# A change to a kernel

A Trainium2 kernel in Tile. Each change is traced through the code before it is run; then its result is given, and at the end why.

## The inputs

From the reference program:

~~~python
D_MODEL = 1024
BATCH = 1
SEQ = 512
DEPTH = 2
CHUNK = 64
Q_BLOCK = 128
RMS_EPS = 1e-6
ROPE_THETA = 500000.0
MLA_ROPE_THETA = 10000.0
MACARON_WEIGHT = 0.5
N_MOD = 9
D_FF = 2816
FOX_HEADS = 8
FOX_HD = 64
FOX_GATE_BIAS = 3.0
DSA_HEADS = 8
DSA_HD = 64
DSA_ROT = DSA_HD // 4
IDX_HEADS = 4
IDX_HD = 64
IDX_ROT = IDX_HD // 4
DSA_TOPK_MAX = 256
MLA_HEADS = 8
MLA_NOPE = 128
MLA_ROPE = 64
MLA_V = 128
MLA_Q_LORA = 384
MLA_KV_LORA = 256
MLA_DOWN = MLA_Q_LORA + MLA_KV_LORA + MLA_ROPE
HYB_SIZES = (FOX_HEADS * FOX_HD, FOX_HEADS * FOX_HD, FOX_HEADS * FOX_HD, FOX_HEADS,
             DSA_HEADS * DSA_HD, DSA_HEADS * DSA_HD, DSA_HEADS * DSA_HD,
             IDX_HEADS * IDX_HD, IDX_HEADS, IDX_HD)
HYB_IN = sum(HYB_SIZES)
HYB_OUT = FOX_HEADS * FOX_HD + DSA_HEADS * DSA_HD
N_EVEN = (DEPTH + 1) // 2
N_ODD = DEPTH // 2
D_FF_2 = 4 * D_MODEL
EPS = 1e-6
NEG_BIG = -1e30
M_HEADS = 4
M_DIM = D_MODEL // 16
M_WIDTH = M_HEADS * M_DIM
M_CONV = 4
M_CHUNK = 128
def setup_inputs(seed=0):
    out = dict(first_inputs(seed))
    for name, value in second_inputs(seed + 1).items():
        if name != "x":
            out[name + "_2"] = value
    return out
def setup_inputs(seed=0):
    import zlib
    import numpy as np
    out = dict(_drawn_inputs(seed))
    spreads = {}
    factors = {'norm_g': 5.083,
     'fox_b_f': 3.504,
     'mla_q_norm': 8.0,
     'mla_kv_norm': 8.0,
     'mlstm_norm_g_2': 8.0,
     'diff_q_norm_g_2': 7.515,
     'diff_k_norm_g_2': 7.57,
     'diff_subln_g_2': 4.37,
     'hgrn_lb_param_2': 3.283,
     'hgrn_norm_g_2': 8.0}
    for name, (base, spread) in spreads.items():
        noise = np.random.default_rng([zlib.crc32(name.encode()), seed]).standard_normal(out[name].shape)
        drawn = base * np.exp(spread * noise) if base else spread * noise
        out[name] = __import__('jax').numpy.asarray(drawn.astype(out[name].dtype))
    for name, factor in factors.items():
        out[name] = (out[name] * factor).astype(out[name].dtype)
    return out
~~~

## The kernel

This version passes the check below. Parts that the changes do not touch are left out, as marked.

~~~python
import math
from collections import deque
from contextlib import ExitStack
import numpy as np
import concourse.bass as bass
import concourse.tile as tile
from concourse import mybir
from concourse._compat import with_exitstack
F32 = mybir.dt.float32
F32R = mybir.dt.float32r
BF16 = mybir.dt.bfloat16
I32 = mybir.dt.int32
# ... lines 13 to 17 left out
P = 128
S = 512
D = 1024
KD = D // P
NT = S // P
HALF = S // 2
FF = 2816
FF2 = 4096
EPS = 1e-6
# ... lines 27 to 52 left out
def _consts():
# ... lines 54 to 60 left out
    def rot(half):
# ... lines 62 to 82 left out
    return cols, keep, np.ascontiguousarray(np.concatenate(parts, axis=1))
# ... lines 84 to 89 left out
        for hi, lo, k0, kn, n in self.parts:
# ... lines 91 to 95 left out
        for hi, lo, k0, kn, n in self.parts:
# ... lines 97 to 101 left out
class Kern:
# ... lines 103 to 108 left out
        self.wp = pool("wp")
        self.np_ = pool("np")
        self.up = pool("up")
        self.ps = pool("ps", space=PSUM)
# ... lines 113 to 119 left out
        self.live = deque()
        self.slots_used = 0
        self.mod = {}
    def nm(self, s="t"):
        self.uid += 1
        return f"{s}_{self.uid}"
    def pa(self, tag="a"):
        return self.ps.tile([P, 512], F32, tag=tag, name=self.nm("ps" + tag), bufs={"a": 5, "t": 2, "o": 1}[tag])
# ... lines 128 to 131 left out
    def act(self, out, in_, func, **k):
        i = None
        want = TABLE.get(func)
        if want is not None and want != self.table:
            i = self.nc.scalar.preload_act_table_set(want).ins
            for n in self.users:
                self.after(i, n)
            self.table, self.users, self.loader = want, [], i.name
        a = self.nc.scalar.activation(out, in_, func, **k)
        if want is not None:
            self.after(a.ins, self.loader)
            self.users.append(a.ins.name)
        return a
# ... lines 145 to 147 left out
    def add_w(self, key, src, kn, n, pieces=None, gap=False):
# ... lines 149 to 160 left out
    def add_ada(self, i, j, parts=range(8)):
        a = self.A["ada_w"][i, :, j * D:(j + 1) * D].rearrange("(p k) n -> p k n", k=KD)
        for q in parts:
            g, k = q // 4, q % 4 * 2
            self.plan.append(dict(kind="ada", i=i, j=j, g=g, k=k, kn=2, n=512,
                                  src=[(0, 2, 0, a[:, k:k + 2, g * 512:(g + 1) * 512])]))
    def add_rows(self, key, n, blocks):
        ids = [len(self.plan)]
        self.plan.append(dict(kind="w", key=key, k0=0, kn=2 * len(blocks), n=n, src=[
            (2 * b, 2, 0, a.rearrange("(k p) n -> p k n", p=P)) for b, a in enumerate(blocks)]))
# ... lines 171 to 175 left out
            raw = self.wp.tile([P, PART], F32, tag="raw", name=self.nm("raw"), bufs=RAW_BUFS)
# ... lines 177 to 191 left out
        raw = e["raw"]
        m = e["kn"] * e["n"]
        if e["kind"] == "w":
            hi = self.wp.tile([P, PART], F32R, tag="hi", name=self.nm("hi"), bufs=W_BUFS)
# ... lines 196 to 239 left out
    def mm(self, out, l, r, start, stop):
        self.nc.tensor.matmul(out, l, r, start=start, stop=stop)
    def mm3(self, out, L, R, start, stop):
        self.mm(out, L[0], R[0], start, False)
        self.mm(out, L[0], R[1], False, False)
        self.mm(out, L[1], R[0], False, stop)
    def tr(self, out, in_):
        p = in_.shape[0]
        self.nc.tensor.transpose(out, in_, self.ident[:p, :p])
    def c(self, name):
        o, n = COLS[name]
        return self.cst[:, o:o + n]
    def ada_done(self, i, j, g, acc, row=False):
        nc = self.nc
        def fin():
            h = slice(g * 4, g * 4 + 4)
            r = self.mods[:, i * 9 + j, h]
            pt = self.pa("t")
            if row:
                v = self.wp.tile([P, 512], F32, tag="ada", name=self.nm("ada"), bufs=2)
                self.act(v[0:1], acc[0:1], AF.Copy)
                for k in range(4):
                    self.mm(pt[:, k:k + 1], v[0:1, k * P:(k + 1) * P], self.c("ones")[0:1, 0:1], True, True)
                s = pt[:, 0:4]
            else:
                for k in range(4):
                    self.tr(pt[:, k * P:(k + 1) * P], acc[:, k * P:(k + 1) * P])
                nc.vector.tensor_reduce(r, pt.rearrange("p (a b) -> p a b", b=P), op=ALU.add, axis=AX.X)
                s = r
            nc.vector.tensor_tensor(r, s, self.adab(i * 9 + j)[:, h], op=ALU.add)
            if j % 3 == 1:
                nc.vector.scalar_tensor_tensor(r, r, 1.0, self.ng[:, i * 3 + j // 3, h], op0=ALU.add, op1=ALU.mult)
# ... lines 272 to 275 left out
        self.pend.append(fin)
# ... lines 277 to 283 left out
    def norm_begin(self, A, B=None, F=None, pool=None):
        return dict(A=A, B=B, F=F, r={}, acc={}, acc2={}, n={0: 0, 1: 0}, pool=pool, pe=self.pa("o") if pool else None)
    def norm_sq(self, N, j, half):
        src = self.hT[:, j, half * HALF:(half + 1) * HALF]
        N["n"][half] += 1
        if N["pe"] is not None:
            sq = N["pool"].tile([P, HALF], F32, tag="nsq", name=self.nm("nsq"), bufs=4)
            if j % 2:
                self.nc.vector.tensor_tensor(sq, src, src, op=ALU.mult)
            else:
                self.act(sq, src, AF.Square)
            self.mm(N["pe"][:, half * HALF:(half + 1) * HALF], self.c("ones"), sq, j == 0, j == KD - 1)
            return
        with self.tc.high_priority():
            for acc, scale in ((N["acc"], None), (N["acc2"], N["F"])):
                if acc is N["acc2"] and scale is None:
                    continue
                k = {} if scale is None else dict(scale=scale[:, j:j + 1])
                if half not in acc:
                    acc[half] = self.np_.tile([P, HALF], F32, tag="nacc", name=self.nm("nacc"), bufs=4)
                    self.act(acc[half], src, AF.Square, **k)
                else:
# ... lines 306 to 320 stand in the diff
    def norm_fin(self, N, half, js=range(KD)):
        with self.tc.high_priority():
            self.norm_fin_(N, half, js)
    def norm_fin_(self, N, half, js):
        nc = self.nc
        assert N["n"][half] == KD
        sl = slice(half * HALF, (half + 1) * HALF)
# ... lines 328 to 330 left out
        nt = lambda tag: pool.tile([P, HALF], F32, tag=tag, name=self.nm(tag), bufs=nb if tag == "nv" else 2)
        if N["pe"] is not None:
            ps = N["pe"][:, sl]
        else:
            ps = self.pa("o")
            self.mm(ps[:, :HALF], self.c("ones"), N["acc"][half], True, True)
        new = half not in N["r"]
        r = N["r"][half] = nt("rstd") if new else N["r"][half]
# ... lines 339 to 351 stand in the diff
            v = nt("nv")
            nc.vector.scalar_tensor_tensor(v, src, a, r, op0=ALU.mult, op1=ALU.mult)
            hi, lo = self.uh[:, j, sl], self.ul[:, j, sl]
            if N["B"] is not None:
                b = N["B"][:, j:j + 1]
                self.act(hi, v, AF.Identity, bias=b)
                nc.vector.scalar_tensor_tensor(lo, v, b, hi.bitcast(F32), op0=ALU.add, op1=ALU.subtract)
            else:
                self.act(hi, v, AF.Copy)
                nc.vector.tensor_tensor(lo, v, hi.bitcast(F32), op=ALU.subtract)
        if N["F"] is not None:
            r1 = nt("rstd")
            self.rstd(ps[:, :HALF], D, nt("nv"), r1, nt("nv"))
            for j in range(KD):
                src = self.hT[:, j, sl]
                nc.vector.scalar_tensor_tensor(src, src, N["F"][:, j:j + 1], r1, op0=ALU.mult, op1=ALU.mult)
    def u(self, k, t0=0, t1=S):
        return self.uh[:, k, t0:t1], self.ul[:, k, t0:t1]
    def resid(self, ps, j, t0, t1, G):
        h = self.hT[:, j, t0:t1]
        if G is None:
            self.nc.vector.tensor_tensor(h, ps, h, op=ALU.add)
        else:
            self.nc.vector.scalar_tensor_tensor(h, ps, G[:, j:j + 1], h, op0=ALU.mult, op1=ALU.add)
    def proj(self, ps, w, c0, M, t0=0, t1=S, ks=range(KD)):
        for k in ks:
            self.mm3(ps[:M, t0:t1], w.at(k, c0, c0 + M), self.u(k, t0, t1), k == 0, k == KD - 1)
    def proj_tok(self, ps, w, n, t):
        for k in range(KD):
# ... lines 381 to 387 stand in the diff
                         k == 0, k == nk - 1)
            j = c * 2 + dc
            self.resid(ps[:, t0:t1], j, t0, t1, G)
            if last and N is not None:
                for half in range(2):
                    if t0 <= half * HALF and (half + 1) * HALF <= t1:
                        self.norm_sq(N, j, half)
            self.tick()
        if not last:
            for c in range(4):
                w = self.get(key + (c,))
                for dc in range(2):
                    yield lambda w=w, c=c, dc=dc: run(w, c, dc, 0, S)
# ... lines 401 to 403 left out
        for c in range(late[0]):
            w = self.get(key + (c,))
            for dc in range(2):
                yield lambda w=w, c=c, dc=dc: run(w, c, dc, 0, S)
            yield lambda c=c: self.rel(key + (c,))
        ws = {}
        for half in range(2):
            for c in late:
                if half == 0:
                    ws[c] = self.get(key + (c,))
                for dc in range(2):
                    yield lambda c=c, dc=dc, half=half: run(ws[c], c, dc, half * HALF, (half + 1) * HALF)
# ... lines 416 to 419 left out
    def plan_ffn(self, i, jj, ada=()):
        A = self.A
        ada = [(a, k) for a in ada for k in range(KD)]
        st = dict(key=0, done=0)
# ... lines 424 to 449 left out
    def run_ffn(self, i, jj, N, first=None):
        nc, tc = self.nc, self.tc
        with tc.tile_pool(name=self.nm("ffn"), bufs=1) as ph:
# ... lines 453 to 509 left out
    def run_mlp(self, l, N):
        nc, tc = self.nc, self.tc
        with tc.tile_pool(name=self.nm("mlp"), bufs=1) as ph:
            acts = {}
            def epi(f, pu):
                s = ph.tile([P, S], F32, tag="s", name=self.nm("s"), bufs=2)
                self.act(s, pu, AF.Relu)
                a = ph.tile([P, S], F32, tag="a", name=self.nm("a"), bufs=2)
                nc.vector.scalar_tensor_tensor(a, pu, 0.0, s, op0=ALU.max, op1=ALU.mult)
                hi = ph.tile([P, S], F32R, tag="ah", name=self.nm("ah"), bufs=11)
                lo = ph.tile([P, S], F32R, tag="al", name=self.nm("al"), bufs=11)
                self.act(hi, a, AF.Copy)
                nc.vector.tensor_tensor(lo, a, hi.bitcast(F32), op=ALU.subtract)
                acts[f] = (hi, lo)
            def unit(n):
                w = self.get(("up", l, n))
                if n == 0:
                    pss = [self.pa("a") for _ in range(2)]
                    for half in range(2):
                        for fc in range(2):
                            self.proj(pss[fc], w, fc * P, P, half * HALF, (half + 1) * HALF)
# ... lines 531 to 550 left out
    def rope_tables(self, ph, pos, inv):
        nc = self.nc
        C, Sn = self.ropeC, self.ropeS
        t = [ph.tile([P, S], F32, tag=f"rt{i}", name=self.nm("rt")) for i in range(2)]
# ... lines 555 to 557 left out
        nc.vector.tensor_scalar(n, ang, 1.0 / (2 * math.pi), magic, op0=ALU.mult, op1=ALU.add)
        nc.vector.tensor_scalar(n, n, -magic, None, op0=ALU.add)
        two_pi = 2 * math.pi
        rest = two_pi
        for bits in (8, 8, 8, None):
# ... lines 563 to 568 left out
            nc.vector.scalar_tensor_tensor(ang, n, -cst, ang, op0=ALU.mult, op1=ALU.add)
        lim = 3.1415925
        nc.vector.tensor_scalar(ang, ang, lim, -lim, op0=ALU.min, op1=ALU.max)
        self.act(Sn, ang, AF.Sin)
        self.act(n, ang, AF.Sin, scale=0.5)
        self.act(n, n, AF.Square)
        nc.vector.tensor_scalar(C, n, -2.0, 1.0, op0=ALU.mult, op1=ALU.add)
# ... lines 576 to 586 stand in the diff
        j = 0
        for i, f in enumerate(main):
            f()
            want = (i + 1) * m // n if n else m
            while j < want:
# ... lines 592 to 598 left out
    def transposes(self, e, PT, i):
        pt = self.pa("t")
        for j in range(i + 1):
            self.tr(pt[:, j * P:(j + 1) * P], e[:, j * P:(j + 1) * P])
        self.act(PT[:, 0:i + 1, i * P:(i + 1) * P],
                                  pt[:, :(i + 1) * P].rearrange("p (a b) -> p a b", b=P), AF.Copy)
    def pv(self, out, v, PT):
        for j in range(NT):
            self.mm(out[:, j * P:], v(j), PT[:, j, j * P:], j == 0, j == NT - 1)
    def head_steps(self, T, soft, v, outrows, after, pb=2, getpt=None):
        st = {}
        def s_(i):
            st["e", i] = soft(i)
        def t_(i):
            if i == 0:
                st["PT"] = getpt() if getpt else T("PT", pb, F32, (P, NT, S))
# ... lines 615 to 618 left out
        return [lambda i=i: s_(i) for i in range(NT)], [lambda i=i: t_(i) for i in range(NT)], v_
    def pipeline(self, heads):
        out, prev = [], None
        for s, t, v in heads:
            if prev is None:
                out += [s[0], s[1], s[2], t[0], s[3], t[1]]
            else:
                pt, pv = prev
                out += [s[0], pt[2], s[1], pt[3], pv, s[2], t[0], s[3], t[1]]
            prev = (t, v)
        t, v = prev
        out += [t[2], t[3], v]
        return out
    def softmax(self, T, src, n, scale=1.0):
        nc = self.nc
        m = T("mx", 4, F32, (P, 1))
        nc.vector.tensor_reduce(m, src, op=ALU.max, axis=AX.X, negate=True)
        if scale != 1.0:
            nc.vector.tensor_scalar(m, m, scale, None, op0=ALU.mult)
        e, sm, rc = T("e", 4), T("sm_", 4, F32, (P, 1)), T("rc", 4, F32, (P, 1))
        self.act(e[:, :n], src, AF.Exp, bias=m, scale=scale, accum_out=sm)
        nc.vector.reciprocal(rc, sm)
        return e, rc
    def split_ps(self, T, ps, tag, bufs, out=None):
        hi, lo = out or (T(tag + "h", bufs, F32R), T(tag + "l", bufs, F32R))
        self.act(hi, ps, AF.Copy)
        self.nc.vector.tensor_tensor(lo, ps, hi.bitcast(F32), op=ALU.subtract)
# ... lines 646 to 672 left out
        for half in range(2):
# ... lines 674 to 698 left out
    def run_hybrid(self, N):
# ... lines 700 to 702 left out
        with tc.tile_pool(name="hyb", bufs=1) as ph:
# ... lines 704 to 723 left out
            pt = self.pa("t")
# ... lines 725 to 794 left out
            def dsa_soft(h):
                def soft(i):
# ... lines 797 to 800 left out
                    if i == 0:
                        self.mm(ps[:, :n], self.identb, self.chunkb, False, True)
                        src = ps[:, :n]
                    else:
                        L = T("L", 2)
                        nc.vector.tensor_tensor(L[:, :n], ps[:, :n], M[:, i, :n], op=ALU.add)
                        src = L[:, :n]
# ... lines 808 to 811 left out
            def heads(p, soft, v, base):
                res = []
                for hh in range(2):
# ... lines 815 to 822 left out
                    res.append(self.head_steps(T, soft(h), lambda j, h=h: v[:, j, h * 64:(h + 1) * 64], rows, after, 1))
                return self.pipeline(res)
# ... lines 825 to 827 left out
            def dq(p):
                def f(ps):
                    qk["dqs", p] = T("rs", 1)
                    self.act(qk["dqs", p], ps, AF.Copy, scale=0.125)
                    qk["dq", p] = T("q", 2)
                return self.chunk_group(("dq", p), f)
            def dk(p):
                def f(ps):
                    qk["dks", p] = T("rs2", 1)
                    self.act(qk["dks", p], ps, AF.Copy)
# ... lines 838 to 840 left out
            for p in range(4):
# ... lines 842 to 844 left out
                else:
# ... lines 846 to 852 left out
                    dvt["v"] = T("dv", 1, F32, (P, NT, 512))
# ... lines 854 to 868 left out
    def wo_tile(self, key, c, act, G):
        w = self.get(key + (c,))
        for dc in range(2):
            ps = self.pa("t")
            for k in range(4):
                hi, lo = act(k)
                self.mm3(ps, w.at(k, dc * P, (dc + 1) * P), (hi, lo), k == 0, k == 3)
            self.resid(ps, c * 2 + dc, 0, S, G)
            self.tick()
        self.rel(key + (c,))
    def softplus_neg(self, T, x, t, dst):
        nc = self.nc
        n = x.shape[0]
        w, r = T("ra")[:n], T("rb")[:n]
        self.act(t, x, AF.Abs)
# ... lines 884 to 890 stand in the diff
        self.act(t, x, AF.Relu, scale=-1.0)
        nc.vector.tensor_tensor(dst, dst, t, op=ALU.add)
    def plan_mla(self):
        A = self.A
        wd, uq, ukv, wo = A["mla_w_down"][0], A["mla_w_uq"][0], A["mla_w_ukv"][0], A["mla_w_out"][0]
# ... lines 896 to 908 left out
    def run_mla(self, N):
        nc, tc = self.nc, self.tc
        G = self.modv(1, 5)
        with tc.tile_pool(name="mla", bufs=1) as ph:
            T = lambda tag, bufs=1, dt=F32, shape=(P, S): ph.tile(list(shape), dt, tag=tag, name=self.nm(tag), bufs=bufs)
# ... lines 914 to 920 left out
            def take(j, ps):
                self.act(cs[j], ps, AF.Copy)
                acc = accq if j < 3 else acck
                if j in (0, 3):
                    self.act(acc, ps, AF.Square)
                else:
                    sq = T("e", 4)
                    self.act(sq, ps, AF.Square)
                    nc.vector.tensor_tensor(acc, acc, sq, op=ALU.add)
            def apply(js, acc, dim, g):
                ps = self.pa("o")
                self.mm(ps, self.c("ones"), acc, True, True)
                r = T("rb")
                self.rstd(ps, dim, T("ra"), r, T("kr"))
                for j in js:
                    v = T("e", 4)
                    nc.vector.scalar_tensor_tensor(v, cs[j], g[:, j - js[0]:j - js[0] + 1], r, op0=ALU.mult, op1=ALU.mult)
                    self.act(ch[:, j, :], v, AF.Copy)
                    nc.vector.tensor_tensor(cl[:, j, :], v, ch[:, j, :].bitcast(F32), op=ALU.subtract)
# ... lines 940 to 950 left out
            self.act(krs[:64], ps[:64], AF.Copy)
            self.act(krs[64:], ps[:64], AF.Copy)
# ... lines 953 to 1024 left out
            def heads(p):
                res = []
# ... lines 1027 to 1072 left out
    def normblk(self, T, ps, mat, dim, gain, dst):
        nc = self.nc
        sq = T("nq", 2)
        self.act(sq, ps, AF.Square)
        def two():
            p2 = self.pa("t")
            self.mm(p2, self.c(mat), sq, True, True)
            self.rstd(p2, dim, T("ra"), sq, T("rb"))
            nc.vector.scalar_tensor_tensor(dst, ps, gain, sq, op0=ALU.mult, op1=ALU.mult)
        return two
    def split_sb(self, T, y, tags):
        hi, lo = (T(t, 4 if t == "hx" else 1, F32R) for t in tags)
        self.act(hi, y, AF.Copy)
        self.nc.vector.tensor_tensor(lo, y, hi.bitcast(F32), op=ALU.subtract)
        return hi, lo
    def sigmoid(self, T, ps, dst, times_x):
# ... lines 1089 to 1091 left out
        self.act(t, t, AF.Exp, scale=-1.0)
        self.act(t, t, AF.Ln, bias=1.0)
        self.act(dst, ps, AF.Relu, scale=-1.0)
        nc.vector.tensor_tensor(t, t, dst, op=ALU.add)
        self.act(dst, t, AF.Exp, scale=-1.0)
        if times_x:
            nc.vector.tensor_tensor(dst, dst, ps, op=ALU.mult)
    def run_mix2(self, l, N):
        nc, tc = self.nc, self.tc
        with tc.tile_pool(name=f"mx{l}", bufs=1) as ph:
            T = lambda tag, bufs=1, dt=F32, shape=(P, S): ph.tile(list(shape), dt, tag=tag, name=self.nm(tag), bufs=bufs)
# ... lines 1103 to 1107 left out
            for c, ps in enumerate(pss[:2]):
                hq.append(T(f"hq{c}"))
                self.act(hq[c], ps, AF.Silu)
            for c in range(4):
                if c < 2:
                    ps = pss[2 + c]
                else:
                    w = self.get(("mk", l))
                    ps = self.pa("a")
                    self.proj(ps, w, (c % 2) * P, P)
                    if c == 3:
# ... lines 1119 to 1125 stand in the diff
                mqk.append(T(f"mqk{c}"))
                self.act(mqk[c], y, AF.Silu)
                if c >= 2:
                    nc.vector.tensor_scalar(mqk[c], mqk[c], 0.125, None, op0=ALU.mult)
                self.tick()
            hk, hB = [], []
            w = self.get(("hf", l))
            for c in range(2):
# ... lines 1134 to 1136 left out
                self.act(xs, ps, AF.Copy)
                self.act(z, xs, AF.Abs)
                self.act(z, z, AF.Exp, scale=-1.0)
                self.act(L, z, AF.Ln, bias=1.0)
# ... lines 1141 to 1143 left out
                nc.vector.tensor_tensor(z, rx, L, op=ALU.add)
                self.act(k, z, AF.Exp, scale=-1.0)
                g = z
                if l == 0:
                    self.act(xs, xs, AF.Relu, scale=-1.0)
                    nc.vector.scalar_tensor_tensor(g, xs, -1.0, L, op0=ALU.mult, op1=ALU.subtract)
                else:
                    nc.vector.tensor_scalar(k, k, self.lb1m[:, c:c + 1], None, op0=ALU.mult)
                    self.act(rx, rx, AF.Exp, scale=-1.0)
                    self.act(xs, xs, AF.Relu, scale=-1.0)
                    self.act(xs, xs, AF.Exp, scale=-1.0)
                    nc.vector.scalar_tensor_tensor(xs, rx, self.lb[:, c:c + 1], xs, op0=ALU.mult, op1=ALU.add)
                    self.act(xs, xs, AF.Ln)
                    nc.vector.tensor_tensor(g, xs, L, op=ALU.subtract)
                B = T(f"hB{c}")
                hB.append(B)
                nc.vector.tensor_tensor_scan(B, self.reset, g, 0.0, ALU.mult, ALU.add)
# ... lines 1161 to 1167 left out
            fx, sp, ig, t0 = T("e", 4)[:4], T("e", 4)[:4], T("e", 4)[:4], T("e", 4)[:4]
            self.act(fx, ps[0:4], AF.Identity, bias=self.gateb[0:4, l:l + 1])
            self.act(ig, ps[32:36], AF.Identity, bias=self.gateb[32:36, l:l + 1])
            self.softplus_neg(T, fx, t0, sp)
            nF, g, Mr = fx, ig, t0
            nc.vector.tensor_tensor_scan(nF, sp, sp, 0.0, ALU.add, ALU.max)
            nc.vector.tensor_tensor(g, ig, nF, op=ALU.add)
# ... lines 1175 to 1191 stand in the diff
            mix, po, gate = {}, {}, {}
            def ggate(x, c, silu):
                def f(ps):
                    gate[x, c] = T("gate")
                    self.sigmoid(T, ps, gate[x, c], silu)
                return self.chunk_group((x, l, c), f)
            def hgrn(c):
                st = {}
                B, q, k = hB[c], hq[c], hk[c]
                def base():
                    d = T("hx", 4)
                    self.act(d, B, AF.Exp)
# ... lines 1204 to 1207 left out
                    nc.vector.tensor_tensor(d2.rearrange("p (c m) -> p c m", m=64), B8[:, :, 63:64].to_broadcast([P, 8, 64]), B8, op=ALU.subtract)
                    self.act(d2, d2, AF.Exp)
# ... lines 1210 to 1212 left out
                    self.act(e, B8[:, :, 63], AF.Exp)
# ... lines 1214 to 1244 left out
                def tiles(a, b, sl):
                    ps = self.pa("a")
                    for t in range(NT):
                        self.mm(ps[:, t * P:(t + 1) * P], a[sl, t * P:(t + 1) * P], b[sl, t * P:(t + 1) * P], True, True)
                    return ps.rearrange("p (t c) -> p t c", c=P)
                def start_head(hh):
                    sl = slice(64 * hh, 64 * hh + 64)
                    AT = st["AT", hh] = T("PT", 2, F32, (P, NT * S))
                    nc.vector.tensor_tensor(diag(AT), tiles(k, q, sl), self.ident[:, None, :].to_broadcast([P, NT, P]), op=ALU.mult)
                    p6 = self.pa("a")
                    for t in range(NT):
                        self.mm(p6[:64, t * 64:(t + 1) * 64], st["KE"][sl, t * P:t * P + 64], st["QE"][sl, t * P + 64:(t + 1) * P], True, True)
                    self.act(diag(AT)[:64, :, 64:P], p6[:64, 0:256].rearrange("p (t c) -> p t c", c=64), AF.Copy)
                    p1 = self.pa("a")
                    Q1, Q2 = st["Q1"], st["Q2"]
                    for i in range(2):
                        self.mm(p1[:, i * P:(i + 1) * P], Q1[sl, 2 * i * P:(2 * i + 1) * P], Q1[sl, (2 * i + 1) * P:(2 * i + 2) * P], True, True)
                    self.act(AT[:, 512:1792].rearrange("p (a b) -> p a b", b=640)[:, :, 0:P],
                             p1[:, 0:256].rearrange("p (a b) -> p a b", b=P), AF.Copy)
                    p2 = self.pa("a")
                    for j in range(2):
                        self.mm(p2[:, j * 256:(j + 1) * 256], Q2[sl, j * P:(j + 1) * P], Q2[sl, 256:512], True, True)
                    self.act(AT[:, 640:1152], p2, AF.Copy)
                def level(m):
# ... lines 1269 to 1271 left out
                    nc.vector.tensor_tensor(v(d), B3, B3[:, :, m - 1:m].to_broadcast([P, S // (2 * m), 2 * m]), op=ALU.subtract)
                    self.act(d, d, AF.Abs)
                    self.act(d, d, AF.Exp, scale=-1.0)
# ... lines 1275 to 1277 left out
                def lvmm(m, hh):
                    z = st["Z"]
                    ps = tiles(z, z, slice(64 * hh, 64 * hh + 64))
                    nc.vector.copy_predicated(diag(st["AT", hh]), self.lv[m][:, None, :].to_broadcast([P, NT, P]), ps)
                def pvs(out, v, AT):
                    o = 512
                    for j in range(NT):
                        self.mm(out[:, j * P:(j + 1) * P], v(j), AT[:, j * P:(j + 1) * P], j == 0, j == NT - 1)
                        if j < NT - 1:
                            w = (NT - 1 - j) * P
                            self.mm(out[:, (j + 1) * P:], v(j), AT[:, o:o + w], False, False)
# ... lines 1289 to 1296 left out
                def fin():
# ... lines 1298 to 1303 left out
                return steps + [lambda: pv(0), lambda: pv(1), fin]
            def ml_soft(h):
                def soft(i):
# ... lines 1307 to 1310 left out
                    self.mm(pg[:, :wdt], self.sel8[:, h:h + 1].to_broadcast([P, P]), gs[:, :wdt], True, False)
                    self.mm(pg[:, i * P:n], self.identb, self.causal, False, True)
                    pq = self.pa("a")
                    self.mm(pq[:, :n], mqk[h // 2][b:b + 64, i * P:n], mqk[2 + h // 2][b:b + 64, :n], True, True)
                    e = T("e", 4)
                    self.act(e[:, :n], pg[:, :n], AF.Exp, bias=mcol[:, i, h:h + 1])
                    den = T("den", 4, F32, (P, 2))
                    nc.vector.scalar_tensor_tensor(e[:, :n], e[:, :n], 1.0, pq[:, :n], op0=ALU.mult, op1=ALU.mult, accum_out=den[:, 0:1])
# ... lines 1319 to 1325 stand in the diff
                res, st = [], {}
                for hh in range(2):
                    h = 2 * p + hh
                    def rows(hh=hh):
                        if hh == 0:
# ... lines 1331 to 1333 left out
                        if hh == 1:
                            st["y"] = T("nh")
                            st["n"] = self.normblk(T, po["o"], "blk", 64, self.mng[:, l:l + 1], st["y"])
                    res.append(self.head_steps(T, ml_soft(h), lambda j, h=h: mv[:, j, h * 64:(h + 1) * 64], rows, after))
                def fin():
                    st["n"]()
                    nc.vector.tensor_tensor(st["y"], st["y"], gate["mo", p], op=ALU.mult)
                    mix[p] = self.split_sb(T, st["y"], (f"mqk{p}", f"mqk{2 + p}"))
                return self.pipeline(res) + [fin]
            qk = {}
            def aqk(x, h):
                st = {}
                def f(ps):
                    st["y"] = T("as", 2)
                    st["n"] = self.normblk(T, ps, "blk", 64, (self.qg if x == "aq" else self.kg)[:, l:l + 1], st["y"])
                def g():
                    st["n"]()
# ... lines 1351 to 1357 left out
            def df_soft(h):
                def soft(i):
                    n = (i + 1) * P
                    es = []
                    for c in range(2):
                        b = 64 * c
                        ps = self.pa("a")
                        self.mm(ps[:, :n], qk["aq", h][b:b + 64, i * P:n], qk["ak", h][b:b + 64, :n], True, False)
                        self.mm(ps[:, i * P:n], self.identb, self.causal, False, True)
# ... lines 1367 to 1373 stand in the diff
            av = {}
            def diff(hs):
                res = []
                for h in hs:
                    def rows():
# ... lines 1379 to 1384 left out
                    res.append(self.head_steps(T, df_soft(h), lambda j, h=h: av[h // 2][:, j, (h % 2) * P:(h % 2 + 1) * P], rows, after))
                return self.pipeline(res)
            self.weave(self.tok_groups(("mv", l), 256, mv, 0) + [ggate("hg", 0, True)] + aqks(0), hgrn(0))
            self.weave([ggate("hg", 1, True)] + aqks(1), hgrn(1))
            av[0] = T("hv", 1, F32, (P, NT, 256))
            self.weave([ggate("mo", 0, False)] + self.tok_groups(("av", l, 0), 256, av[0], 0), mlstm(0))
            self.weave([ggate("mo", 1, False)] + aqks(2)[:0], mlstm(1))
            av[1] = T("mv", 1, F32, (P, NT, 256))
# ... lines 1393 to 1399 left out
    def start(self):
# ... lines 1401 to 1407 left out
        self.eps = self.ct([P, 1], name="eps")
        self.hT = self.ct([P, KD, S], name="hT")
        self.mods = self.ct([P, 18, KD], name="mods")
        self.ropeC, self.ropeS = self.ct([P, S], name="rC"), self.ct([P, S], name="rS")
# ... lines 1412 to 1419 left out
        self.lp = tc.tile_pool(name="late", bufs=1)
        ph = self.lp.__enter__()
        sp = tc.tile_pool(name="start", bufs=1)
        xp = sp.__enter__()
# ... lines 1424 to 1426 left out
        st = [ph.tile([P, P], F32, name=f"st{i}", tag=f"st{i}") for i in range(4)]
# ... lines 1428 to 1433 left out
        xs = [xp.tile([P, D], F32, name=f"x{t}", tag=f"x{t}") for t in range(NT)]
        for t in range(NT):
# ... lines 1436 to 1459 left out
        def rows_t(s_, V, a, b):
            pt = self.pa("t")
# ... lines 1462 to 1467 left out
        for t_ in range(NT):
            for g in range(2):
                pt = self.pa("a")
# ... lines 1471 to 1474 left out
        for half in range(2):
# ... lines 1476 to 1501 left out
        T = {}
# ... lines 1503 to 1530 left out
        def masks():
            nc.gpsimd.memset(self.sel8.bitcast(F32), 0.0)
            for b in (0, 32):
                self.act(self.sel8[b:b + 8], self.ident[b:b + 8, b:b + 8], AF.Copy)
# ... lines 1535 to 1546 left out
        def bounds():
            t = ph.tile([P, 4], F32, name="lbt")
            m = ph.tile([P, 2], F32, name="lbm")
            nc.vector.tensor_tensor(m, lbp[:, 0:2], lbp[:, 2:4], op=ALU.max)
            for l in range(2):
                nc.vector.tensor_tensor(t[:, 2 * l:2 * l + 2], lbp[:, 2 * l:2 * l + 2], m, op=ALU.subtract)
            self.act(t, t, AF.Exp)
            nc.vector.tensor_tensor(m, t[:, 0:2], t[:, 2:4], op=ALU.add)
            nc.vector.reciprocal(m, m)
            for l in range(2):
                nc.vector.tensor_tensor(t[:, 2 * l:2 * l + 2], t[:, 2 * l:2 * l + 2], m, op=ALU.mult)
            nc.vector.tensor_tensor(self.lb, t[:, 0:2], t[:, 2:4], op=ALU.add)
            nc.vector.tensor_tensor(self.lb, self.lb, t[:, 0:2], op=ALU.subtract)
            nc.vector.tensor_scalar(self.lb1m, self.lb, -1.0, 1.0, op0=ALU.mult, op1=ALU.add)
            pr = ph.tile([P, 4, 64], F32, name="lpr")
            l4 = T["lam"].rearrange("p (a two c) -> p a two c", two=2, c=64)
            nc.vector.tensor_tensor(pr, l4[:, :, 0], l4[:, :, 1], op=ALU.mult)
            ls = ph.tile([P, 4], F32, name="lsum")
            nc.vector.tensor_reduce(ls, pr, op=ALU.add, axis=AX.X)
            self.act(ls, ls, AF.Exp)
            for l in range(2):
                li = 0.8 - 0.6 * math.exp(-0.3 * l)
                nl = self.nlam[:, l:l + 1]
                nc.vector.tensor_tensor(nl, ls[:, 2 * l + 1:2 * l + 2], ls[:, 2 * l:2 * l + 1], op=ALU.subtract)
                nc.vector.tensor_scalar(nl, nl, -li, None, op0=ALU.add)
                nc.vector.tensor_scalar(self.sg[:, l:l + 1], self.sg[:, l:l + 1], 1.0 - li, None, op0=ALU.mult)
        def tables():
            pos = ph.tile([P, S], F32, name="pos")
            nc.vector.tensor_copy(pos, T["posi"])
            self.rope_tables(ph, pos, self.c("inv8"))
        self.bg += [lambda: None] * 40 + [loads] + [lambda: None] * 10 + [masks, bounds, tables]
        return rest
    def rope_again(self, pos, inv):
        nc, tc = self.nc, self.tc
        with tc.tile_pool(name=self.nm("rp"), bufs=1) as ph:
            p = ph.tile([P, S], F32, name=self.nm("pos"))
            if pos:
                i = ph.tile([P, S], I32, name=self.nm("posi"))
                nc.scalar.dma_start(i, self.A["positions"].to_broadcast([P, S]))
                nc.vector.tensor_copy(p, i)
# ... lines 1587 to 1603 stand in the diff
        n = len(stages) if steps is None else steps
        on = lambda s: stages.index(s) < n
        self.plan_ffn(0, 0, [(0, 2), (0, 4), (0, 3), (0, 5), (0, 7), (0, 6), (0, 8)])
        if on("hyb"):
            self.plan_hybrid()
# ... lines 1609 to 1649 left out
        self.store()
# ... lines 1651 to 1674 left out
~~~

## The check

Each version is built for the chip and then run in the instruction-level simulator with its race detector on. The run must end, and the outputs must be finite and agree with the reference within bounds. A version can fail by a data race, a semaphore race, a deadlock, NaN or inf, wrong values, a read of memory that it has not written, or a refusal by the build. The simulator fills memory that was never written with NaN and refuses most reads of bytes that still belong to an earlier tile. Tile gives a tile its slot at its first write; tiles of one tag take their slots in the order in which the code first writes them, while other ready work may be reordered; a deadlock over slots is found when the kernel is built. The race detector takes semaphore waits and drains, with what follows from them, as order. Queue order serves between TensorE's matmuls and transposes, except in the row-tile case below; on another engine it does not order a compute instruction's write after an earlier compute instruction's read, whatever the distance. It also counts as data races, when nothing orders them, two engines on one PSUM bank and 32-partition quadrant, reads included; two matmuls from different row tiles of one tiling mode into one bank and quadrant; and two Pool instructions in which different Q7 cores both read or both write the same 16 partitions, the cores being counted from each operand's start partition. A wait on an engine's compute instruction covers its earlier compute instructions. Most reads of SBUF or PSUM bytes last written under another tensor's name are refused, padding included.

## Change 1, to the kernel above

~~~diff
--- before.py
+++ after.py
@@ -306,15 +306,16 @@
                     sq = self.np_.tile([P, HALF], F32, tag="nsq", name=self.nm("nsq"), bufs=2)
                     self.act(sq, src, AF.Square, **k)
                     self.nc.vector.tensor_tensor(acc[half], acc[half], sq, op=ALU.add)
-    def rstd(self, ps, dim, x, r, t, eps=EPS):
+    def rstd(self, ps, dim, x, r, t, eps=EPS, dve=False):
         nc = self.nc
-        nc.vector.tensor_scalar(x, ps, 1.0 / dim, eps, op0=ALU.mult, op1=ALU.add)
-        if eps:
-            self.act(r, ps, AF.Ln, bias=self.eps, scale=1.0 / dim)
-        else:
-            self.act(r, ps, AF.Ln, scale=1.0 / dim)
+        if dve:
+            nc.vector.tensor_scalar(x, ps, 1.0 / dim, eps, op0=ALU.mult, op1=ALU.add)
+        b = dict(bias=self.eps) if eps else {}
+        self.act(r, ps, AF.Ln, scale=1.0 / dim, **b)
         self.act(r, r, AF.Exp, scale=-0.5)
-        nc.vector.tensor_tensor(t, r, r, op=ALU.mult)
+        self.act(t, r, AF.Square)
+        if not dve:
+            self.act(x, ps, AF.Identity, scale=1.0 / dim, **b)
         nc.vector.tensor_tensor(x, x, t, op=ALU.mult)
         nc.vector.scalar_tensor_tensor(r, x, -3.0, r, op0=ALU.add, op1=ALU.mult)
         return r
@@ -339,13 +340,13 @@
         if not new:
             pass
         elif N["F"] is None:
-            self.rstd(ps[:, :HALF], D, nt("nv"), r, nt("nv"))
+            self.rstd(ps[:, :HALF], D, nt("nv"), r, nt("nv"), dve=True)
         else:
             self.mm(ps[:, HALF:], self.c("ones"), N["acc2"][half], True, True)
             y = nt("nv")
             nc.vector.tensor_scalar(y, ps[:, :HALF], EPS, EPS * EPS * D, op0=ALU.mult, op1=ALU.add)
             nc.vector.scalar_tensor_tensor(y, ps[:, HALF:], 4.0, y, op0=ALU.mult, op1=ALU.add)
-            self.rstd(y, D, nt("nv"), r, nt("nv"), 0.0)
+            self.rstd(y, D, y, r, nt("nv"), 0.0)
         for j in js:
             a = N["A"][:, j:j + 1]
             src = self.hT[:, j, sl]
@@ -381,7 +382,7 @@
             self.mm3(ps[:, :n], self.u(k, t * P, (t + 1) * P), w.at(k, 0, n), k == 0, k == KD - 1)
     def out_group(self, key, nk, act, G, last, N):
         def run(w, c, dc, t0, t1):
-            ps = self.pa("t")
+            ps = self.pa("a" if (2 * c + dc) % 3 == 2 else "t")
             for k in range(nk):
                 hi, lo = act(k)
                 self.mm3(ps[:, t0:t1], w.at(k, dc * P, (dc + 1) * P), (hi[:, t0:t1], lo[:, t0:t1]),
@@ -576,11 +577,11 @@
     def rope(self, T, src, dst, rot):
         nc = self.nc
         ps = self.pa("a")
-        self.mm(ps, self.c(rot), src, True, True)
         a, b = T("ra"), T("rb")
-        nc.vector.tensor_tensor(a, src, self.ropeC, op=ALU.mult)
-        nc.vector.tensor_tensor(b, ps, self.ropeS, op=ALU.mult)
-        nc.gpsimd.tensor_tensor(dst, a, b, op=ALU.add)
+        nc.vector.tensor_tensor(b, src, self.ropeS, op=ALU.mult)
+        self.mm(ps, self.c(rot), b, True, True)
+        nc.gpsimd.tensor_tensor(a, src, self.ropeC, op=ALU.mult)
+        nc.vector.tensor_tensor(dst, ps, a, op=ALU.add)
     def weave(self, main, side):
         main, side = list(main), list(side)
         n, m = len(main), len(side)
@@ -884,7 +885,7 @@
         self.act(t, t, AF.Exp, scale=-1.0)
         nc.vector.tensor_scalar(w, t, 1.0, None, op0=ALU.add)
         self.act(dst, w, AF.Ln)
-        nc.vector.reciprocal(r, w)
+        self.act(r, dst, AF.Exp, scale=-1.0)
         nc.vector.scalar_tensor_tensor(t, w, -1.0, t, op0=ALU.add, op1=ALU.subtract)
         nc.vector.tensor_tensor(t, t, r, op=ALU.mult)
         nc.vector.tensor_tensor(dst, dst, t, op=ALU.subtract)
@@ -1119,7 +1120,7 @@
                         self.rel(("mk", l))
                 y = T("nh")
                 cw = lambda j: self.conv[:, (l * 4 + j) * 4 + c:(l * 4 + j) * 4 + c + 1]
-                nc.vector.tensor_scalar(y, ps, cw(3), None, op0=ALU.mult)
+                self.act(y, ps, AF.Copy, scale=cw(3))
                 for j in (2, 1, 0):
                     s = 3 - j
                     nc.vector.scalar_tensor_tensor(y[:, s:], ps[:, :S - s], cw(j), y[:, s:], op0=ALU.mult, op1=ALU.add)
@@ -1175,17 +1176,18 @@
             nc.vector.tensor_tensor_scan(Mr, g, g, 0.0, ALU.max, ALU.max)
             nc.vector.tensor_tensor(sp, Mr, nF, op=ALU.subtract)
             gs = T("gh", 1, F32R)
-            nc.gpsimd.memset(gs.bitcast(F32), 0.0)
+            gf = gs.bitcast(F32)
+            nc.gpsimd.memset(gf, 0.0)
             self.act(gs[0:4], g, AF.Copy)
-            nc.vector.tensor_tensor(gs[32:36], g, gs[0:4].bitcast(F32), op=ALU.subtract)
+            nc.vector.tensor_tensor(gs[32:36], g, gf[0:4], op=ALU.subtract)
             hv, mv = T("hv", 1, F32, (P, NT, 256)), T("mv", 1, F32, (P, NT, 256))
             for f in self.tok_groups(("hi", l), 256, hv, 0):
                 f()
+            mcol = T("mcol", 1, F32, (P, NT, 8))
             pt = self.pa("t")
             for t in range(NT):
-                self.tr(pt[:, t * 8:t * 8 + 4], Mr[:, t * P:(t + 1) * P])
-                self.tr(pt[:, t * 8 + 4:t * 8 + 8], sp[:, t * P:(t + 1) * P])
-            mcol = T("mcol", 1, F32, (P, NT, 8))
+                for i, r in enumerate((Mr, sp)):
+                    self.tr(pt[:, t * 8 + 4 * i:t * 8 + 4 * i + 4], r[:, t * P:(t + 1) * P])
             ptv = pt[:, :32].rearrange("p (a b) -> p a b", b=8)
             nc.vector.tensor_scalar(mcol[:, :, 0:4], ptv[:, :, 0:4], -1.0, None, op0=ALU.mult)
             self.act(mcol[:, :, 4:8], ptv[:, :, 4:8], AF.Exp, scale=-1.0)
@@ -1319,7 +1321,7 @@
                     nc.vector.tensor_scalar(den[:, 1:2], den[:, 0:1], -1.0, mcol[:, i, 4 + h:5 + h], op0=ALU.mult, op1=ALU.max)
                     nc.vector.tensor_tensor(den[:, 1:2], den[:, 1:2], den[:, 0:1], op=ALU.max)
                     nc.vector.reciprocal(den[:, 0:1], den[:, 1:2])
-                    nc.vector.tensor_scalar(e[:, :n], e[:, :n], den[:, 0:1], None, op0=ALU.mult)
+                    self.act(e[:, :n], e[:, :n], AF.Copy, scale=den[:, 0:1])
                     return e
                 return soft
             def mlstm(p):
@@ -1367,7 +1369,7 @@
                         es.append(self.softmax(T, ps[:, :n], n))
                     (e0, r0), (e1, r1) = es
                     nc.vector.tensor_scalar(r1, r1, self.nlam[:, l:l + 1], None, op0=ALU.mult)
-                    nc.vector.tensor_scalar(e0[:, :n], e0[:, :n], r0, None, op0=ALU.mult)
+                    self.act(e0[:, :n], e0[:, :n], AF.Copy, scale=r0)
                     nc.vector.scalar_tensor_tensor(e0[:, :n], e1[:, :n], r1, e0[:, :n], op0=ALU.mult, op1=ALU.add)
                     return e0
                 return soft
@@ -1587,17 +1589,18 @@
             else:
                 nc.gpsimd.iota(p, pattern=[[1, S]], base=0, channel_multiplier=0, allow_small_or_imprecise_dtypes=True)
             self.rope_tables(ph, p, self.c(inv))
-    def store(self, src=None):
+    def store(self):
         nc, tc = self.nc, self.tc
-        with tc.tile_pool(name=self.nm("st"), bufs=1) as ph:
-            for t in range(NT):
-                o = ph.tile([P, D], F32, tag="o", name=self.nm("o"), bufs=2)
+        with tc.tile_pool(name="st", bufs=1) as ph:
+            for half in range(2):
                 for g in range(2):
-                    pt = self.pa("t")
-                    for k in range(4):
-                        self.tr(pt[:, k * P:(k + 1) * P], self.hT[:, g * 4 + k, t * P:(t + 1) * P])
-                    (nc.vector.tensor_copy if g else lambda a, b: self.act(a, b, AF.Copy))(o[:, g * 512:(g + 1) * 512], pt)
-                nc.sync.dma_start(self.out[0, t * P:(t + 1) * P, :], o)
+                    for t in (2 * half, 2 * half + 1):
+                        o = ph.tile([P, 512], F32, tag="o", name=self.nm("o"), bufs=8)
+                        pt = self.pa("a")
+                        for k in range(4):
+                            self.tr(pt[:, k * P:(k + 1) * P], self.hT[:, g * 4 + k, t * P:(t + 1) * P])
+                        (nc.vector.tensor_copy if t % 2 else lambda a, b: self.act(a, b, AF.Copy))(o, pt)
+                        nc.sync.dma_start(self.out[0, t * P:(t + 1) * P, g * 512:(g + 1) * 512], o)
     def run(self):
         steps = self.upto
         stages = ["ffn00", "hyb", "ffn01", "ffn10", "mla", "ffn11", "mix0", "mlp0", "mix1", "mlp1"]
~~~

### Trace

1. Hunks in order.
 - `rstd`: t and, with dve False, x move to the Scalar engine. With dve False, the order of first writes changes from x, r, t to r, t, x.
 - `norm_fin_`: one call gets `dve=True`. The F call passes y as both ps and x, so one "nv" tile fewer.
 - `out_group`: j = 2 and 5 take PSUM tag "a" (5 bufs) instead of "t" (2).
 - `rope`: the sine product moves before the rotation matmul, the cosine product goes to Pool, and the sum goes to Vector.
 - `softplus_neg`: r becomes exp(-dst).
 - conv: the first tap goes on Scalar.
 - `gf` alias, `mcol` tile() call moved up, transposes in a loop.
 - `ml_soft` and `df_soft`: scaling of e goes on Scalar.
 - `store`: 8 "o" tiles of [P,512], PSUM tag "a", 8 DMAs.

2. `rstd` arithmetic. Let a = ps/dim + eps. Before, x = a, r = exp(-0.5 ln a), t = r*r, x = a*r², r = (x-3)*r. After, `self.act(t, r, AF.Square)` gives r², and `self.act(x, ps, AF.Identity, scale=1.0 / dim, **b)` gives ps/dim + eps. This is the same a, through the same `self.eps` that Ln already reads in the old line. With dve True, x comes from the old Vector line. Each path writes x exactly once before `tensor_tensor(x, x, t)`. The engine computes func(scale*in+bias) in fp32, as the Trainium skill's page "ScalarE: Activation LUTs" states, with identity and square at 1 ULP. The correction x-3 therefore keeps its accuracy.

3. Does any caller destroy ps before the late read? In `normblk`, ps = p2 (PSUM), x = "ra", r = sq, t = "rb". Writing sq happens after the matmul has read it, and p2 stays intact. In `apply`, ps is tag "o", x "ra", r "rb", t "kr", all separate. In the F branch, ps = x = y: Ln reads y, Exp and Square touch r and t, then Identity writes y in place with scale 1/D and no bias, because eps = 0.0 is falsy. Before, the added eps was 0.0 as well. The values agree. The in-place write comes after the only other reader, Ln, on a tracked tile. This closes.

4. Slots in `rstd`. For r1 both x and t are "nv"; t now takes its slot first and x second. Both are live together as before, and the F case drops from y, x, t to y, t. The peak is no larger whatever nb is. For "ra" against "rb": `rope` and `normblk` now write rb then ra, while `softplus_neg` writes ra then rb. Could these cross with one slot each? Within each tag, first writes go in code order, so every earlier user of both tags gets both before a later one gets either. The earliest unfinished user can always proceed, since its own releases need nothing of a later user.

5. `out_group`. j = 2c+dc runs 0..7, so tags are t,t,a,t,t,a,t,t. The matmuls fill `ps[:, t0:t1]`, then `self.resid` reads exactly that range, then `tick`. On late halves each run takes a new tile: half 0 uses columns 0:256, half 1 uses 256:512. Each accumulation starts with k == 0 on its own bank, so no other group's written-bits are cleared. Can all five "a" banks be held by tiles that wait for this one? Among the visible holders are `pss` of 2 in `run_mlp` and 4 in `run_mix2`; the ffn unit, `chunk_group` and the ada accumulator lie in left-out lines. The new tile opens and closes within one call and needs only weights, acts, hT and, where it is given, G. Nothing printed holds five across it.

6. `rope`. Old: dst = src*C + (R^T src)*S. New: dst = src*C + R^T(src*S). These are equal when S has the same value on the two rows that R pairs. `rope_tables` makes Sn as Sin of an angle from pos and an inv column. A pair in half-split rotation shares one frequency, and rows not rotated have zero columns in R or S. If the minus sign sat in inv instead of R, the result would change sign; `def rot(half)` and the inv columns are left out. A function named rot that builds a matrix per half-width is the natural holder of the sign, but that is not a printed fact. For MLA, krs carries the 64 rows twice, still with equal frequencies in each pair.

7. `rope` legality. b = "rb" is written in full by Vector from src and ropeS, both SBUF starting at partition 0. The matmul reads fp32 b, of the same dtype as the T tiles that src comes from. Pool reads src and ropeC and writes a: three SBUF operands, so the PSUM page's ban on GpSimd is kept. Vector reads ps and a, one PSUM input only. If dst were src, both reads of src precede the write through tracked accesses. Pool works each core's own partitions with one start, and its consumer is Vector behind a Tile wait.

8. `softplus_neg`. dst = ln(w), w = 1+t in [1,2], so exp(-dst) = 1/w up to about exp's ULP error. r only multiplies w-1-t, a rounding remainder near 1e-7, so its error vanishes. dst is read before the `subtract` changes it. "rb" is still written before its read.

9. Conv. `self.act(y, ps, AF.Copy, scale=cw(3))` writes all 512 columns of y; taps 2,1,0 then add `ps[:, :S-s]` into `y[:, s:]`. Scalar and Vector touch one PSUM bank, but the first tap's reader depends on y, so the two are ordered. Is a [P,1] scale legal with Copy? The Scalar page names per-partition pointer operands for scale, and adds that operands work the same whichever table is read. `cw(3)` is a one-column slice. The same answer serves scale=den[:, 0:1] and scale=r0, both fp32 [P,1] and written by `reciprocal` before.

10. Mixer gates. `gf` is the whole-tile fp32 view; `gf[0:4]` is the same bytes as before, with memset, then Copy to rows 0..3, then a subtract with both inputs at partition 0 and output at 32. `mcol` gets its slot at the `tensor_scalar` write as before, so the earlier tile() call changes nothing. The loop: i=0, Mr goes to columns 8t..8t+4; i=1, sp goes to 8t+4..8t+8; for t=3 that is 24..28 and 28..32. `ptv` reads 32 columns, all written. The names i and r are rebound in `run_mix2`, but the printed closures take i as their own parameter.

11. `ml_soft` and `df_soft`. e is scaled in place over :n, den's reciprocal precedes it, and the later `scalar_tensor_tensor` adds e1*r1 to the scaled e0. Product and order match.

12. `store`. (half,g,t) gives t=0,1 with g=0, then g=1; then t=2,3. All 8 blocks of 128x512 are written once. Each bank receives four transposes over 512 columns, all then copied. Eight tiles with 8 slots never wrap; 8 x 2 KiB = 16 KiB against 8 KiB before, opened after the stage pools, with the persistent total left out. `self.store()` passes no argument, so the dropped parameter is harmless in the printed call.

13. Weighing. No fault is found on the printed lines. The riskiest new access is the rotation of a product already multiplied by sine. It rests on `nc.vector.tensor_tensor(b, src, self.ropeS, op=ALU.mult)` before `self.mm(ps, self.c(rot), b, True, True)`, with equal sine across a pair; the sign placement is unseen. The next risk is "a" bank pressure in `out_group`, bounded by its open-and-close within one call. The forecast is that the version is expected to pass, with wrong values as the main alternative.

Verdict before the run: it passes the check (chance of passing: 84 in 100).

### Result

The version passed the check.

## Why change 1 passed

A near version deadlocked:

~~~text
DeadlockException: Deadlock detected!
Tile nv_3172_16511 (needed by I-16517, InstActivation from kernel.py::140) is waiting for a slot of tag 'nv' of pool 'np' (bufs=2); all of that tag's slots are held by nv_3171_16508, nv_3173_16512.
Tile hi_3230_16947 (needed by I-16949, InstActivation from kernel.py::140) is waiting for a slot of tag 'hi' of pool 'wp' (bufs=4); all of that tag's slots are held by hi_3191_16621, hi_3194_16627, hi_3200_16663, hi_3203_16669.
Tile pso_3210_16703 (needed by I-16704, InstMatmult from kernel.py::241) is waiting for a slot of tag 'o' of pool 'ps' (bufs=1); all of that tag's slots are held by pso_3169_16504.
[cut]
~~~

From that version to this one (the hunks that bear on the fault; 7 others are left out):

~~~diff
--- before.py
+++ after.py
@@ -307,11 +307,14 @@
                     self.act(sq, src, AF.Square, **k)
                     self.nc.vector.tensor_tensor(acc[half], acc[half], sq, op=ALU.add)
-    def rstd(self, ps, dim, x, r, t, eps=EPS):
+    def rstd(self, ps, dim, x, r, t, eps=EPS, dve=False):
         nc = self.nc
+        if dve:
+            nc.vector.tensor_scalar(x, ps, 1.0 / dim, eps, op0=ALU.mult, op1=ALU.add)
         b = dict(bias=self.eps) if eps else {}
         self.act(r, ps, AF.Ln, scale=1.0 / dim, **b)
         self.act(r, r, AF.Exp, scale=-0.5)
         self.act(t, r, AF.Square)
-        self.act(x, ps, AF.Identity, scale=1.0 / dim, **b)
+        if not dve:
+            self.act(x, ps, AF.Identity, scale=1.0 / dim, **b)
         nc.vector.tensor_tensor(x, x, t, op=ALU.mult)
         nc.vector.scalar_tensor_tensor(r, x, -3.0, r, op0=ALU.add, op1=ALU.mult)
@@ -344,5 +347,5 @@
             nc.vector.tensor_scalar(y, ps[:, :HALF], EPS, EPS * EPS * D, op0=ALU.mult, op1=ALU.add)
             nc.vector.scalar_tensor_tensor(y, ps[:, HALF:], 4.0, y, op0=ALU.mult, op1=ALU.add)
-            self.rstd(y, D, nt("nv"), r, nt("nv"), 0.0)
+            self.rstd(y, D, y, r, nt("nv"), 0.0)
         for j in js:
             a = N["A"][:, j:j + 1]
~~~

The tightest place is the `F` branch of `norm_fin_`. The message gives tag `nv` in pool `np` two slots. Slots go by first write.

In the near version that branch called `self.rstd(y, D, nt("nv"), r, nt("nv"), 0.0)`. The numbering fits it: `nv_3171_16508` is y, then comes a gap for y's two Vector writes, then `nv_3172_16511` is x and `nv_3173_16512` is t. `self.act(t, r, AF.Square)` gave t the second slot. The late `self.act(x, ps, AF.Identity, ...)` then needed a third, while y could not be released because that same instruction reads it. That is I-16517, waiting on holders 3171 and 3173. The waits for tags `o` and `hi` are likely downstream, since `pso_3169_16504` belongs to the same norm.

The passing version hands y in as x: `self.rstd(y, D, y, r, nt("nv"), 0.0)`. Only y and t exist, and Identity scales y in place after Ln has read it.

The kernel before the change also had three tiles, but wrote x first. Ln was then y's last reader, so t could take y's slot. The deciding rule, slot at first write, is Tile's as the check states it; the count of two comes from the message.

On a chip. No chip run of this version is shown, and a pass in the simulator leaves that open.

The trace in hindsight. The forecast was right. Step 4 decided it with "drops from y, x, t to y, t", though it did not say that, with x now first written after t, a third tile would hang the build.

Step 4 is false in "gets both before a later one gets either": in `rope` the last reader of b is `self.mm(ps, self.c(rot), b, True, True)`, which does not touch a, so tag "rb" can pass to a later user before "ra" is written. The order within each tag still holds.

Steps 5, 6 and 12 leaned on left-out lines. The pass settles, for the simulator, the "a" bank pressure, the sign placement in `rot` and the space for the "o" tiles.

To carry over. When a helper's first write to a scratch tile moves behind another tile's first write, count the tiles of that tag live at that write, with the input it still reads, against the tag's slots.
